# A change to a kernel

A Trainium2 kernel in raw Bass. Each change is traced through the code before it is run; then its result is given, and at the end why.

## The inputs

From the reference program:

~~~python
D_MODEL = 1024
BATCH = 1
SEQ = 256
DEPTH = 2
GRID_W = 64
N_MIXERS = 4
GROUP_WIDTH = D_MODEL // N_MIXERS
HEAD_DIM = 64
Q_BLOCK = 128
EPS = 1e-6
NA_HEADS = GROUP_WIDTH // HEAD_DIM
NA_WIN_ROWS = 8
NA_WIN_COLS = 16
DIFF_HEADS = GROUP_WIDTH // HEAD_DIM
DIFF_QK_DIM = HEAD_DIM // 2
DIFF_V_DIM = HEAD_DIM
GQA_HEADS = GROUP_WIDTH // HEAD_DIM
GQA_KV_HEADS = GQA_HEADS // 2
ROPE_THETA = 10000.0
MLA_HEADS = GROUP_WIDTH // HEAD_DIM
MLA_Q_LORA = GROUP_WIDTH
MLA_KV_LORA = GROUP_WIDTH // 2
MLA_NOPE_DIM = HEAD_DIM
MLA_ROPE_DIM = HEAD_DIM // 2
MLA_V_DIM = HEAD_DIM
D_FF = -(-8 * D_MODEL // (3 * 256)) * 256
IN_SIZES = (
    NA_HEADS * HEAD_DIM, NA_HEADS * HEAD_DIM, NA_HEADS * HEAD_DIM,
    DIFF_HEADS * 2 * DIFF_QK_DIM, DIFF_HEADS * 2 * DIFF_QK_DIM, DIFF_HEADS * DIFF_V_DIM,
    GQA_HEADS * HEAD_DIM, GQA_KV_HEADS * HEAD_DIM, GQA_KV_HEADS * HEAD_DIM,
    MLA_Q_LORA, MLA_KV_LORA, MLA_ROPE_DIM,
)
IN_WIDTH = sum(IN_SIZES)
DEPTH_2 = 4
def setup_inputs(seed=0):
    out = dict(first_inputs(seed))
    for name, value in second_inputs(seed + 1).items():
        if name != "x":
            out[name + "_2"] = value
    return out
def setup_inputs(seed=0):
    import zlib
    import numpy as np
    out = dict(_drawn_inputs(seed))
    spreads = {}
    factors = {'diff_lambda_q2': 3.355,
     'gqa_q_norm': 6.953,
     'gqa_k_norm': 6.639,
     'mla_q_norm': 5.989,
     'mla_kv_norm': 3.4,
     'nsa_q_norm_2': 8.0,
     'nsa_k_norm_2': 8.0,
     'conv_dw_b_2': 6.227,
     'conv_ln_g_2': 4.341,
     'conv_ln_b_2': 8.0,
     'moba_q_norm_2': 8.0,
     'moba_k_norm_2': 8.0}
    for name, (base, spread) in spreads.items():
        noise = np.random.default_rng([zlib.crc32(name.encode()), seed]).standard_normal(out[name].shape)
        drawn = base * np.exp(spread * noise) if base else spread * noise
        out[name] = __import__('jax').numpy.asarray(drawn.astype(out[name].dtype))
    for name, factor in factors.items():
        out[name] = (out[name] * factor).astype(out[name].dtype)
    return out
~~~

## The kernel

This version passes the check below. Parts that the changes do not touch are left out, as marked.

~~~python
import math
from contextlib import ExitStack
import numpy as np
import concourse.bass as bass
from concourse import mybir
F32 = mybir.dt.float32
F32R = mybir.dt.float32r
I32 = mybir.dt.int32
ALU = mybir.AluOpType
ACT = mybir.ActivationFunctionType
AX_X = mybir.AxisListType.X
P = 128
S, D = 256, 1024
# ... lines 14 to 18 left out
W = 512
PK = 4
# ... lines 21 to 23 left out
HD = 64
# ... lines 25 to 35 left out
TAPS = 31
CONV_PE = 6
PAIR_STEPS = 20
STEP_ORDER = (4, 12, 5, 13, 6, 7, 14, 8, 9, 15, 10, 11, 0, 1, 2, 3, 16, 17, 18, 19)
TURN_LAG = 3
# ... lines 41 to 47 stand in the diff
PADDED = S + TAPS + 2
SHIFTED = S + 4 * (LAGS - 1)
LAYERS = [("A", 0), ("A", 1), ("nsa", 0), ("sb", 1), ("conv", 2), ("moba", 3)]
def rope_tables(pos, width):
    half = width // 2
# ... lines 53 to 58 left out
def constant_tables():
# ... lines 60 to 62 left out
    row, col = t // GRID, t % GRID
    both = {"ident": np.eye(P), "ones": np.ones((P, P))}
    c1, s1 = rope_tables(row, HD // 2)
# ... lines 66 to 69 left out
    first = {
# ... lines 71 to 73 left out
        "df_scale": np.array([[32.0 ** -0.5 / df_slope(2 * a + p // HD) for a in range(2)] for p in range(P)]),
        "gq_cos": tiles(np.concatenate([c1, c2], 1)), "gq_sin": tiles(np.concatenate([s1, s2], 1)),
# ... lines 76 to 81 left out
        "before": tiles(np.where(t[:, None] < t[None, :], 0.0, NEG))[:, np.r_[0:S, S + P:2 * S]],
# ... lines 83 to 95 left out
class Piece:
    def __init__(self, index, slot, parts):
        self.index, self.slot, self.parts = index, slot, parts
        self.floats = sum(kt * n for _, kt, n, _ in parts)
        self.before = -1
# ... lines 101 to 111 left out
        p.before = self.holder.get(p.slot, -1)
# ... lines 113 to 118 left out
    def __init__(self, kind, counts=None, chunks=None, out=None, gain=None, layer=None, post=None,
                 row=None, l=None, uq=None, ukv=None, cmp=None, variant=None,
                 first=None, n=None, per=None, ups=None, downs=None, kt=None):
        self.kind, self.counts = kind, counts or {}
        self.chunks, self.out, self.gain, self.layer, self.post = chunks, out, gain, layer, post
        self.order = None
        self.mix = None
        self.then = None
        self.opens = None
        self.before = None
        self.row, self.l, self.uq, self.ukv, self.cmp = row, l, uq, ukv, cmp
# ... lines 130 to 137 left out
        for k0 in range(0, kt_all, PK):
# ... lines 139 to 143 left out
    ph = Phase("gemm", chunks=chunks, out=out)
    if out == "proj":
        ph.counts = {"evac_a": len(chunks), "evac_d": len(chunks)}
    elif out == "gated":
        ph.counts = {"pad_ready": 1, "tap_tr": 1, "tap_evac": 1, "evac_a": len(chunks) // 2, "evac_d": len(chunks) // 2}
    elif out == "y":
        ph.counts = {"tile_done": len(chunks), "y_sq": TT * len(chunks), "x_written": 2 * TT}
    else:
        ph.counts = {"x_written": TT * len(chunks)}
# ... lines 153 to 165 left out
    for index, (kind, l) in enumerate(LAYERS):
# ... lines 167 to 296 left out
def first_second_block(nc, A, out, conv_rows, where_both, where_first, where_second):
    plan, phases = make_plan(A)
    with ExitStack() as ctx:
        def sb(name, shape, dt=F32):
# ... lines 301 to 303 left out
        sem = {name: ctx.enter_context(nc.semaphore(name)) for name in SEMS}
# ... lines 305 to 315 left out
        prob = sb("prob", [P, 4, TT, S])
        probT = sb("probT", [P, 2, TT * S])
# ... lines 318 to 349 left out
        tr = ps("tr", [P, 2, W])
# ... lines 351 to 363 left out
        def c1(name):
            a, b = where_first[name]
            return region[:, 2048 + a:2048 + b]
# ... lines 367 to 419 left out
        def unit(q, k, outs, bias=None, scale=1.0, gate=None, pair=None, causal=False):
            return dict(q=q, k=k, outs=outs, bias=bias, scale=scale, gate=gate, pair=pair,
# ... lines 422 to 424 left out
        def scores_of(slot):
            return prob[:, slot, :, :].rearrange("p t s -> p (t s)")
        def turn_index(j):
            return JOBS_EARLY + j if j < STEPS_EARLY else JOBS_A + j
# ... lines 429 to 434 left out
        def pair_steps():
            steps = []
            def pair(heads, bias=None, scale=1.0, diff=None):
                for qt in range(TT):
                    steps.append(dict(qt=qt, heads=heads, bias=bias and [b[:, S * qt:S * qt + S] for b in bias],
                                      scale=scale, diff=diff))
# ... lines 441 to 443 left out
            for t in range(2):
                pair([head(half_rows(t, HD * u, HD), half_rows(2 + t, HD * u, HD), col("na_v") + HD * (2 * t + u), HD * u, t)
                      for u in range(2)], bias=[na_bias[:, 2 * t + u, :] for u in range(2)], scale=float(HD) ** -0.5)
            for hh in range(DF_H):
                t, row = hh // 2, 64 * (hh % 2)
                pair([dict(q=half_rows(4 + t, row + 32 * m, 32), k=half_rows(6 + t, row + 32 * m, 32),
                           v=[proj[:, kt, col("df_v") + HD * hh:col("df_v") + HD * hh + HD] for kt in range(TT)])
                      for m in range(2)], bias=[c1("dist")] * 2, scale=df_slope(hh), diff=hh)
# ... lines 452 to 466 left out
        def units_nsa():
            us = []
            for hh in NSA_ORDER:
                g = hh // 4
                for b in range(2):
# ... lines 472 to 474 left out
                    us.append(unit(tiles[:, hh, :], tiles[:, (10, 12)[b] + g, :], outs, bias=c2("causal"), causal=True,
                                   scale=float(HD2) ** -0.5, gate=gates[:, :, 8 * (b + 1) + hh], pair=(("open", "inner") if hh % 2 == 0 else ("open", "close"))[b]))
            return us
        def units_moba():
# ... lines 479 to 483 left out
            return [unit(tiles[:, hh, :], tiles[:, H2 + hh, :], outs(hh), bias=c2("causal"), causal=True,
                         scale=float(HD2) ** -0.5, pair="halves") for hh in range(H2)]
        x_tap = h[:, 0, 0:CMP_L * GROUPS * N_CMP]
        c_keyT = h[:, 0, 960:990]
        c_valueT = h[:, 0, 990:1020]
        c_score = h[:, 1, 0:240].rearrange("p (a n) -> p a n", n=N_CMP)
        c_raw = [tiles[0:2 * N_CMP, 16 + b, 0:HD2] for b in range(2)]
# ... lines 491 to 497 stand in the diff
        gq_t2 = [h[:, 1, 384 * t:384 * t + 384].rearrange("p (h c) -> p h c", c=HD) for t in range(TT)]
        head_tab = [post_gain[:, 512 * j:512 * j + 512] for j in range(2)] + \
                   [probT[:, j, :] for j in range(2)]
        head_sq = [prob[:, 2 * t:2 * t + 2, :, :].rearrange("p a t s -> p (a t s)") for t in range(TT)]
        rope_tmp = h[:, 1, :]
# ... lines 503 to 523 left out
        rooms = [prob[:, :, :, :].rearrange("p a t s -> p (a t s)"), h[:, :, :].rearrange("p t d -> p (t d)"),
                 probT[:, :, :].rearrange("p a s -> p (a s)"), post_gain[:, :],
# ... lines 526 to 535 left out
        stacked = [a.rearrange("p (q s) -> p q s", q=4) for a in
                   [flat[:, 20 * S - STACK:20 * S], prob[:, :, :, :].rearrange("p a t s -> p (a t s)")[:, 0:STACK],
                    proj[:, 0, 1536:1536 + STACK], proj[:, 1, 1536:1536 + STACK]]]
        lag_weights = [a.rearrange("p (q j c) -> p q j c", q=4, j=LAGS) for a in
                       [h[:, 0, :], h[:, 1, :], probT[:, :, :].rearrange("p a s -> p (a s)"), post_gain[:, :],
# ... lines 541 to 548 left out
        def jobs_for(kind):
            def two(c, w=P, step=P):
                return [proj[:, t, c + step * i:c + step * i + w] for i in range(2) for t in range(TT)]
            if kind == "A":
                one = [proj[:, t, col("gq_k"):col("gq_k") + P] for t in range(TT)]
                ks = [[kcat[:, t, 2 * j + i, :] for i in range(2) for t in range(TT)] for j in range(2)]
                return [(two(col("df_q")), tiles[:, 4:6, :], 1.0), (two(col("df_k")), tiles[:, 6:8, :], 1.0),
                        (two(col("gq_q")), tiles[:, 8:10, :], -float(HD) ** -0.5), (one, tiles[:, 10:11, :], 1.0),
                        (two(2048, 96, 96), tiles[0:96, 11:13, :], -96.0 ** -0.5),
                        (two(2048 + 192, 96, 96), tiles[0:96, 13:15, :], -96.0 ** -0.5),
                        (ks[0], tiles[0:96, 15:17, :], 1.0), (ks[1], tiles[0:96, 17:19, :], 1.0),
                        (two(col("na_q")), tiles[:, 0:2, :], 1.0), (two(col("na_k")), tiles[:, 2:4, :], 1.0)]
            qs = [(two(2 * P * j), tiles[:, 2 * j:2 * j + 2, :], 1.0) for j in range(4)]
            if kind == "nsa":
                return qs + [(two(c), tiles[:, 8 + 2 * j:10 + 2 * j, :], 1.0)
                             for j, c in enumerate((1024, 1536, 2048, 1280))]
            if kind == "sb":
                qs = [(src, dst, float(HD2) ** -0.5) for src, dst, _ in qs]
            return qs + [(two(D + 2 * P * j), tiles[:, H2 + 2 * j:H2 + 2 * j + 2, :], 1.0) for j in range(4)]
# ... lines 568 to 575 left out
        def _(sp):
            def load(ps_, i=None):
# ... lines 578 to 580 left out
                for j, (at, kt, n, (what, w, *where)) in enumerate(p0.parts):
                    if what == "taps":
                        src = w[where[0]:where[0] + 16].rearrange("l p n -> p l n")
                    else:
                        k0 = along(i, ps_, lambda p: p.parts[j][3][2])
# ... lines 586 to 648 left out
        def _(pool):
            n = Tally()
            done = [0]
            def link(ins):
                done[0] += 1
                ins.then_inc(sem["pool_step"], 1)
                pool.wait_ge(sem["pool_step"], done[0])
            def gq_rotate(ph):
                pool.wait_ge(sem["gq_root"], n["gq_root"] + 1)
                for t in range(TT):
# ... lines 659 to 676 left out
                    ins = nc.gpsimd.tensor_tensor(gq[t][:, 4:6, :], t1[:, 4:6, :], t2[:, 4:6, :], ALU.add)
                    if t < TT - 1:
                        link(ins)
                ins.then_inc(sem["gq_prep"], 1)
            def ml_rotate(ph):
# ... lines 682 to 696 left out
                for t in range(TT):
                    k = bc(proj[:, t, 2432:2464].unsqueeze(1), [P, ML_H, 32])
                    ins = nc.gpsimd.tensor_copy(kcat[:, t, :, HD:HD + 32], k)
                    if t < TT - 1:
                        link(ins)
                ins.then_inc(sem["ml_prep"], 1)
# ... lines 703 to 715 left out
            def conv_stacks():
# ... lines 717 to 720 left out
                pool.wait_ge(sem["pt_evac"], n["pt_evac"] + 2)
# ... lines 722 to 725 left out
                pool.wait_ge(sem["pt_evac"], n["pt_evac"] + 3)
# ... lines 727 to 767 left out
        def _(act):
# ... lines 769 to 771 left out
            def link(ins):
                steps_done[0] += 1
                ins.then_inc(sem["act_step"], 1)
                act.wait_ge(sem["act_step"], steps_done[0])
            def split_hi(ps_, i=None):
# ... lines 777 to 780 left out
                nc.scalar.activation(w_hi[:, p0.slot, 0:p0.floats], raw[:, p0.slot, 0:p0.floats], ACT.Copy)\
                    .then_inc(sem["hi_ready"], 1)
            def split_next(k=2):
                for _ in range(k):
                    if split_at[0] < len(plan.pieces):
                        split_hi([plan.pieces[split_at[0]]])
                        split_at[0] += 1
            def norm(ph):
                for k in range(KT):
# ... lines 790 to 792 left out
                    nc.scalar.activation(hT_hi[:, k, :], norm_bank(k // 2)[:, S * (k % 2):S * (k % 2) + S], ACT.Copy,
                                         scale=g).then_inc(sem["hT_hi"], 1)
# ... lines 795 to 799 left out
                if ph.post is not None:
# ... lines 801 to 804 left out
            def gemm(ph):
                for i, (n0, w, pieces) in enumerate(ph.chunks):
                    if ph.mix is not None and (ph.mix.kind, i) == ("nsa", 5):
                        nsa_ahead(ph.mix)
                    else:
                        split_next()
                    if ph.mix is not None and (ph.mix.kind, i) == ("nsa", 3):
                        cmp_raw(ph.mix, 1)
                        cmp_hi(ph.mix, 0)
                        heads_scale("nsa", 1)
                    if ph.out == "x":
                        continue
                    if ph.out == "y":
                        act.wait_ge(sem["tile_done"], n["tile_done"] + i + 1)
                        y_square(sum_bank(ph, i, 0), 0, i)
                        act.wait_ge(sem["piece_used"], pieces[-1][0] + 1)
                        y_square(sum_bank(ph, i, 1), 1, i)
                        continue
                    if ph.out == "gated":
# ... lines 824 to 841 stand in the diff
                                         scale=norm_rstd[:, 0:1]).then_inc(sem["evac_a"], 1)
                    if ph.mix is not None and ph.mix.kind == "nsa":
                        nc.scalar.activation(proj[:, 1, n0:n0 + w], sum_bank(ph, i, 1)[:, 0:w], ACT.Copy,
                                             scale=norm_rstd[:, 1:2]).then_inc(sem["evac_d"], 1)
                    if ph.mix is not None and (ph.mix.kind, i) in between:
                        act.wait_ge(sem["evac_a"], n["evac_a"] + i + 1)
                        act.wait_ge(sem["evac_d"], n["evac_d"] + i + 1)
                        between[ph.mix.kind, i](ph.mix)
            def rows_padded(j, base):
                act.wait_ge(sem["pt_ready"], base + j + 1)
                nc.scalar.activation(padded_rows(j), pairs(tr[:, j % 2, :]), ACT.Copy).then_inc(sem["pt_evac"], 1)
            def gated(ph, i, n0, w, pieces):
                if i == 0:
                    act.wait_ge(sem["tap_tr"], n["tap_tr"] + 1)
                    taps = up[:, 0, 0:4 * LAGS * KT].rearrange("p (q j k) -> p q j k", q=4, j=LAGS)
                    nc.scalar.activation(lag_taps, taps[:, :, :, 0:CONV_PE], ACT.Copy).then_inc(sem["tap_evac"], 1)
                if i == 2:
                    act.wait_ge(sem["pad_ready"], n["pad_ready"] + 1)
                    for j in range(2):
                        rows_padded(j, n["pt_ready"])
# ... lines 862 to 867 left out
                for t in range(TT):
                    ins = nc.scalar.activation(proj[:, t, D:D + w], sum_bank(ph, i, t), ACT.Sigmoid,
                                               scale=norm_rstd[:, t:t + 1])
                ins.then_inc(sem["evac_a"], 1)
            def vectors_out(slabs, turned):
                act.wait_ge(sem["vec_tr"], turned)
                for s in slabs:
                    nc.scalar.activation(vecT[:, s, 0:VEC_ROWS[s]], tr[:, 0, P * s:P * s + VEC_ROWS[s]], ACT.Copy)\
                        .then_inc(sem["vec_evac"], 1)
                act.wait_ge(sem["vec_evac"], slabs[-1] + 1)
            def evac_job(j, dst, scale, base):
                act.wait_ge(sem["pt_ready"], base + j + 1)
                src = tr[0:dst.shape[0], j % 2, 0:dst.shape[1] * S].rearrange("p (a s) -> p a s", s=S)
                nc.scalar.activation(dst, src, ACT.Copy, scale=scale).then_inc(sem["pt_evac"], 1)
            def heads_square(kind, s):
                views, heads, cols, _ = head_set(kind, s)
# ... lines 884 to 887 left out
            def heads_scale(kind, s):
                views, heads, cols, _ = head_set(kind, s)
                act.wait_ge(sem["heads_root"], n["heads_root"] + s + 1)
                for t in range(TT):
                    for j in range(heads):
                        v = views[t][:, j, :] if heads != 4 else views[t][:, j // 2, j % 2, :]
                        ins = nc.scalar.activation(v, v, ACT.Copy, scale=rstd[:, cols[t] + j:cols[t] + j + 1])
                    ins.then_inc(sem["heads_scaled"], 1)
            def nsa_job(jj, j):
                act.wait_ge(sem["pt_ready"], n["pt_ready"] + jj + 1)
                src = tr[:, jj % 2, :].rearrange("p (a s) -> p a s", s=S)
                nc.scalar.activation(jobs_for("nsa")[j][1], src, ACT.Copy).then_inc(sem["pt_evac"], 1)
            def cmp_hi(ph, b):
# ... lines 901 to 903 left out
                nc.scalar.activation(aux_hi[:, 0:960], x_tap, ACT.Copy).then_inc(sem["aux_hi"], 1)
            def cmp_out(ph, b):
                act.wait_ge(sem["cmp_tr"], n["cmp_tr"] + 2 - b)
                nc.scalar.activation((c_keyT, c_valueT)[b], up[:, b, HD2:HD2 + 30], ACT.Copy)\
                    .then_inc(sem["cmp_evac"], 1)
            def cmp_raw(ph, b):
                act.wait_ge(sem["piece_used"], ph.cmp[b][1] + 1)
                nc.scalar.activation(c_raw[b], up[0:30, b, 0:HD2], ACT.Copy).then_inc(sem["cmp_raw"], 1)
# ... lines 912 to 915 left out
            def nsa_2(ph):
                split_next()
                nsa_job(1, 4)
                heads_square("nsa", 1)
            def nsa_ahead(ph):
                cmp_out(ph, 1)
                cmp_raw(ph, 0)
                split_next()
# ... lines 924 to 933 left out
            def A_1(ph):
                if ph.l == 0:
                    vectors_out((1, 2, 3), 2)
                for k in range(3):
                    act.wait_ge(sem["aux_tr"], n["aux_tr"] + (1 if k < 2 else 2))
                    g = 96 + 2 * ph.l + k if k < 2 else 100 + ph.l
# ... lines 940 to 946 stand in the diff
                nc.scalar.activation(proj[:, 0, A_IN:A_IN + W], tr[:, 0, :], ACT.Copy).then_inc(sem["lat_a"], 1)
            def A_3(ph):
                act.wait_ge(sem["lat_a"], n["lat_a"] + 2)
                act.wait_ge(sem["lat_d"], n["lat_d"] + 2)
                for t in range(TT):
                    kv = proj[:, t, A_IN:A_IN + W].rearrange("p (h c) -> p h c", h=ML_H)
                    nc.scalar.activation(kcat[:, t, :, 0:HD], kv[:, :, 0:HD], ACT.Copy).then_inc(sem["kcat_a"], 1)
                act.wait_ge(sem["lam_ready"], n["lam_ready"] + 1)
                nc.scalar.activation(lam[:, 0:2], lam[:, 2:4], ACT.Exp).then_inc(sem["lam_exp"], 1)
            def nsa_4(ph):
                split_next()
                heads_square("nsa", 2)
            def sb_turned(j0):
                for j in range(j0, j0 + 4):
                    _, dst, scale = jobs_for("sb")[j]
                    evac_job(j, dst, scale, n["pt_ready"])
            between = {("sb", 2): lambda ph: sb_turned(0), ("sb", 4): lambda ph: sb_turned(4),
# ... lines 964 to 967 left out
                       ("mixA", 0): A_0, ("mixA", 1): A_1, ("mixA", 2): A_2, ("mixA", 3): A_3}
            def unit_pipeline(us, jobs, extra={}):
                with_T = [i for i, u in enumerate(us) if u["pair"] != 0]
                for i in range(len(us) + 3):
                    if i < len(us):
# ... lines 973 to 975 left out
                        for qt in range(TT):
                            c, cols = 2 * slot + qt, score_columns(u, qt)
                            dst = scores_of(slot)[:, cols]
                            src = dst if u["bias"] is not None else up[:, i % 2, cols]
                            nc.scalar.activation(dst, src, ACT.Exp, bias=nmx[:, c:c + 1],
                                                 scale=u["scale"], accum_out=den[:, c:c + 1]).then_inc(sem["p_exp"], 1)
                    if i >= 2 and (i - 2) in with_T:
                        j = with_T.index(i - 2)
                        act.wait_ge(sem["pt_ready"], n["pt_ready"] + jobs + j + 1)
# ... lines 985 to 987 left out
                        nc.scalar.activation(probT[:, j % 2, 0:width], tr[:, (jobs + j) % 2, 0:width], ACT.Copy)\
                            .then_inc(sem["pt_evac"], 1)
                    if i in extra:
                        extra[i]()
            def mix_out_hi(ks, n_o):
                act.wait_ge(sem["o_done"], n["o_done"] + n_o)
                for k in ks:
                    nc.scalar.activation(hT_hi[:, k, :], accT[:, k, :], ACT.Copy).then_inc(sem["hT_hi"], 1)
            def pair_exp(step, i):
                slot = i % 4
                act.wait_ge(sem["s_max"], n["s_max"] + i + 1)
                for u in range(2):
                    c, dst = 2 * slot + u, prob[:, slot, u, :]
                    src = dst if step["bias"] is not None else pair_bank(i, u)
                    nc.scalar.activation(dst, src, ACT.Exp, bias=nmx[:, c:c + 1], scale=-1.0,
                                         accum_out=den[:, c:c + 1]).then_inc(sem["p_exp"], 1)
            def mix_A(ph):
                def pair_out_hi(ks):
                    for k in ks:
                        nc.scalar.activation(hT_hi[:, k, :], accT[:, O_PLACE[k], :], ACT.Copy).then_inc(sem["hT_hi"], 1)
                steps = pair_steps()
                for i in range(STEPS_EARLY, len(steps) + TURN_LAG + 1):
                    if i < len(steps):
                        pair_exp(steps[i], i)
                    if 0 <= i - TURN_LAG < len(steps):
                        j = i - TURN_LAG
                        width = S if steps[j]["diff"] is not None else 2 * S
                        act.wait_ge(sem["pt_ready"], n["pt_ready"] + turn_index(j) + 1)
                        if j >= 2:
                            act.wait_ge(sem["o_done"], n["o_done"] + j - 1)
                        nc.scalar.activation(probT[:, j % 2, 0:width], tr[:, j % 2, 0:width], ACT.Copy)\
                            .then_inc(sem["pt_evac"], 1)
                    if i == STEPS_EARLY + TURN_LAG - 1:
                        for j in range(JOBS_EARLY, JOBS_A):
                            _, dst, scale = jobs_for("A")[j]
# ... lines 1023 to 1026 left out
                    if i == DF_LAST + 5:
                        act.wait_ge(sem["o_done"], n["o_done"] + DF_LAST + 1)
                        nc.scalar.activation(h[:, 0, 0:512], acc[:, 1, :], ACT.Copy).then_inc(sem["od_taken"], 1)
# ... lines 1030 to 1038 left out
            def mix_nsa(ph):
                for jj in range(4, 6):
                    nsa_job(jj, jj - 2)
                act.wait_ge(sem["pt_ready"], n["pt_ready"] + 7)
                nc.scalar.activation(c_value[0:N_CMP, :], tr[0:N_CMP, 0, 0:2 * HD2], ACT.Copy)\
                    .then_inc(sem["pt_evac"], 1)
# ... lines 1045 to 1047 left out
                nc.scalar.activation(gates, proj[:, :, 2560:2584], ACT.Exp, scale=-1.0).then_inc(sem["gate_exp"], 1)
                def c_exp():
                    act.wait_ge(sem["c_sub"], n["c_sub"] + 1)
                    nc.scalar.activation(c_score, c_score, ACT.Exp, scale=float(HD2) ** -0.5).then_inc(sem["c_exp"], 1)
# ... lines 1052 to 1091 left out
            def mix_conv(ph):
# ... lines 1093 to 1102 left out
                for k in range(KT + 1):
# ... lines 1104 to 1107 left out
                    if k >= 1:
                        act.wait_ge(sem["silu_ready"], n["silu_ready"] + k)
                        nc.scalar.activation(hT_hi[:, k - 1, :], silu[:, k - 1, :], ACT.Copy).then_inc(sem["hT_hi"], 1)
# ... lines 1111 to 1177 left out
        def _(dve):
# ... lines 1179 to 1181 left out
            def link(ins):
                done[0] += 1
                ins.then_inc(sem["dve_step"], 1)
                dve.wait_ge(sem["dve_step"], done[0])
            def mark(ins):
                done[0] += 1
                ins.then_inc(sem["dve_step"], 1)
# ... lines 1189 to 1194 left out
            def split_next(k=2):
                for _ in range(k):
                    if split_at[0] < len(plan.pieces):
                        split_lo([plan.pieces[split_at[0]]])
                        split_at[0] += 1
            def root(dst, sums, width, a=None, t=None):
                a, t = newton[:, 0:dst.shape[1]] if a is None else a, sums if t is None else t
# ... lines 1202 to 1228 left out
            def gemm(ph):
                dve.wait_ge(sem["rstd_ready"], n["rstd_ready"])
                for i, (n0, w, pieces) in enumerate(ph.chunks):
                    if ph.mix is not None and (ph.mix.kind, i) == ("nsa", 5):
                        for t in range(TT):
                            heads_rope("nsa", 2, t)
                    else:
                        split_next()
                    if ph.mix is not None and (ph.mix.kind, i) == ("nsa", 3):
                        dve.wait_ge(sem["piece_used"], ph.mix.cmp[1][1] + 1)
                        cmp_lo(0)
                        heads_rope("nsa", 1, 0)
                    if ph.out == "y":
# ... lines 1242 to 1244 left out
                                y_gain(ph, sum_bank(ph, i, t), t, i)
                        if i == len(ph.chunks) - 1:
                            add_y(lambda: y_gain(ph, sum_bank(ph, i, 1), 1, i))
                        continue
                    if ph.out == "x" and i == 1:
# ... lines 1250 to 1255 stand in the diff
                    if ph.out == "gated":
                        dve.wait_ge(sem["evac_a"], n["evac_a"] + (i + 1) // 2)
                        for t in range(TT):
                            ins = nc.vector.scalar_tensor_tensor(
                                out=proj[:, t, n0:n0 + w], in0=sum_bank(ph, i, t), scalar=norm_rstd[:, t:t + 1],
                                in1=proj[:, t, D:D + w], op0=ALU.mult, op1=ALU.mult)
                        ins.then_inc(sem["evac_d"], 1)
                        continue
                    if ph.mix is not None and ph.mix.kind == "nsa":
# ... lines 1265 to 1272 left out
                    if ph.mix is not None and (ph.mix.kind, i) in between:
                        dve.wait_ge(sem["evac_d"], n["evac_d"] + i + 1)
                        between[ph.mix.kind, i](ph.mix)
# ... lines 1276 to 1292 left out
            def unit_pipeline(us, extra={}):
                for i in range(len(us) + 3):
                    if i < len(us):
                        u, slot = us[i], i % 4
                        dve.wait_ge(sem["s_ready"], n["s_ready"] + i + 1)
                        sc = up[:, i % 2, :]
                        c = slice(2 * slot, 2 * slot + 2)
                        if u["bias"] is not None:
# ... lines 1301 to 1310 left out
                        nc.vector.tensor_scalar(nmx[:, c], mx[:, c], -u["scale"], None, ALU.mult)\
                            .then_inc(sem["s_max"], 1)
                    if 1 <= i <= len(us):
# ... lines 1314 to 1317 left out
                        if u["gate"] is not None:
# ... lines 1319 to 1321 left out
                        for qt in range(TT):
# ... lines 1323 to 1326 left out
                            elif u["pair"] == 1:
                                nc.vector.scalar_tensor_tensor(out=pq, in0=pq, scalar=r, in1=prob[:, (i - 2) % 4, qt, :],
# ... lines 1329 to 1341 left out
            def A_0(ph):
# ... lines 1343 to 1346 left out
                for t in range(TT):
                    for a, b, r in ((2048, 2304, 12 + t), (2304, 2432, 14 + t)):
                        ins = nc.vector.tensor_scalar(proj[:, t, a:b], proj[:, t, a:b], rstd[:, r:r + 1], None, ALU.mult)
                        if (t, a) != (TT - 1, 2304):
                            link(ins)
                ins.then_inc(sem["prep"], 1)
            def A_1(ph):
# ... lines 1354 to 1358 left out
                for k in range(3):
                    dve.wait_ge(sem["aux_hi"], n["aux_hi"] + (2 if k < 2 else 3))
                    g = 96 + 2 * ph.l + k if k < 2 else 100 + ph.l
                    nc.vector.scalar_tensor_tensor(
                        out=aux_lo[:, S * k:S * k + S], in0=tr[:, k // 2, S * (k % 2):S * (k % 2) + S],
# ... lines 1364 to 1370 stand in the diff
                nc.vector.tensor_copy(proj[:, 1, A_IN:A_IN + W], tr[:, 1, :]).then_inc(sem["lat_d"], 1)
            def A_3(ph):
                lr = lam_rows[:, ph.l, :].rearrange("p (m a c) -> p m a c", m=2, a=2)
                pr = lat_tmp[:, 768:832].rearrange("p (m c) -> p m c", m=2)
                link(nc.vector.tensor_tensor(pr, lr[:, :, 0, :], lr[:, :, 1, :], ALU.mult))
                nc.vector.tensor_reduce(lam[:, 2:4], pr, AX_X, ALU.add).then_inc(sem["lam_ready"], 1)
                dve.wait_ge(sem["na_flip"], n["na_flip"] + 1)
                mask = bc(c1("na_mask").unsqueeze(1), [P, TT, S])
# ... lines 1379 to 1393 left out
            def pair_max(step, i):
                slot = i % 4
                dve.wait_ge(sem["s_ready"], n["s_ready"] + i + 1)
                if step["bias"] is None:
                    nc.vector.tensor_reduce(nmx[:, 2 * slot:2 * slot + 2], pair_banks(i), AX_X, ALU.min)\
                        .then_inc(sem["s_max"], 1)
                else:
                    for u in range(2):
                        ins = nc.vector.tensor_tensor_reduce(
                            prob[:, slot, u, :], pair_bank(i, u), step["bias"][u], -step["scale"], -LOWEST, ALU.add,
                            ALU.min, nmx[:, 2 * slot + u:2 * slot + u + 1])
                    ins.then_inc(sem["s_max"], 1)
            def pair_scaled(step, i):
# ... lines 1407 to 1410 left out
                p0, p1 = prob[:, slot, 0, :], prob[:, slot, 1, :]
                r0, r1 = (rec[:, 2 * slot + u:2 * slot + u + 1] for u in range(2))
                if step["diff"] is not None:
# ... lines 1414 to 1459 left out
            def heads_root(kind, s):
                views, heads, cols, _ = head_set(kind, s)
# ... lines 1462 to 1467 left out
            def heads_rope(kind, s, t):
# ... lines 1469 to 1484 left out
                for a in (0, 64):
                    ins = nc.vector.tensor_tensor(part(tmp, a), part(v, 64 - a), table(128 + a, 192 + a), ALU.mult)
# ... lines 1487 to 1489 left out
            def cmp_taps(b):
# ... lines 1491 to 1493 left out
                dve.wait_ge(sem["pt_evac"], n["pt_evac"] + 2 - b)
# ... lines 1495 to 1559 left out
                    dve.wait_ge(sem["s_ready"], n["s_ready"] + i + 1)
                    nc.vector.tensor_tensor(sb_logit[i], up[:, i % 2, 0:SEEN], c2("before"), ALU.add)\
# ... lines 1562 to 1576 left out
            def mix_conv(ph):
                dve.wait_ge(sem["pad_ready"], n["pad_ready"])
                dve.wait_ge(sem["pt_evac"], n["pt_evac"] + 4)
                first, mine = done[0], KT - CONV_PE
                for j in range(TAPS):
                    for k in range(CONV_PE, KT):
                        src = u_late[:, k - EARLY, j:j + S]
                        if j == 0:
                            ins = nc.vector.tensor_scalar(conv[:, k, :], src, tap(0, k), conv_b[:, k:k + 1], ALU.mult,
                                                          ALU.add)
                        else:
                            dve.wait_ge(sem["dve_step"], first + mine * (j - 1) + k - CONV_PE + 1)
                            ins = nc.vector.scalar_tensor_tensor(out=conv[:, k, :], in0=src, scalar=tap(j, k),
                                                                 in1=conv[:, k, :], op0=ALU.mult, op1=ALU.add)
                        if (j, k) == (TAPS - 1, KT - 1):
                            ins.then_inc(sem["conv_done"], 1)
                        else:
                            ins.then_inc(sem["dve_step"], 1)
# ... lines 1595 to 1609 left out
            def ffn(ph):
# ... lines 1611 to 1613 left out
                if ph.variant == "A":
                    for t in range(TT):
                        ins = nc.vector.tensor_scalar(rstd_diag[:, P * t:P * t + P], ident, norm_rstd[:, t:t + 1], None,
                                                      ALU.mult)
                    ins.then_inc(sem["diag_ready"], 1)
# ... lines 1619 to 1682 left out
            todo = {"norm": norm, "gemm": gemm, "mixA": mix_A, "nsa": mix_nsa, "sb": mix_sb,
                    "conv": mix_conv, "moba": mix_moba, "ffn": ffn}
            for index, ph in enumerate(phases):
                todo[ph.kind](ph)
                if index == 0:
                    split_next(1)
                n.advance(ph)
        @block.tensor
        def _(pe):
# ... lines 1692 to 1704 left out
            def norm(ph):
                if ph.before == "x":
                    return
                if ph.before is None:
# ... lines 1709 to 1712 left out
                if ph.layer is None:
# ... lines 1714 to 1718 left out
            def keep_clock(bank, count):
                for _ in range(count):
# ... lines 1721 to 1727 left out
            def gemm(ph):
                place = {k: j for j, k in enumerate(ph.order or range(KT))}
                for i, (n0, w, pieces) in enumerate(ph.chunks):
# ... lines 1731 to 1738 left out
                    for p, k0, kt in pieces:
# ... lines 1740 to 1742 left out
                        for t in range(TT):
                            for k in range(kt):
                                kk = k0 + k
# ... lines 1746 to 1748 left out
                                             hT_lo[:, kk, P * t:P * t + P], whi[:, k, :], wlo[:, k, :],
                                             kk == 0, kk == KT - 1)
                            if ph.out == "y" and t == 0 and p == pieces[-1][0]:
                                last.then_inc(sem["tile_done"], 1)
                            if ph.opens is not None and ph.opens.before is not None and (i, k0, t) == (0, 0, 0):
# ... lines 1754 to 1759 stand in the diff
                        if ph.out == "gated" and (i, k0) == (0, 0):
                            lag_turn()
                        if ph.out == "gated" and (i, k0) == (2, 0):
                            pe.wait_ge(sem["evac_d"], n["evac_d"] + 1)
                            pe.wait_ge(sem["tap_evac"], n["tap_evac"] + 1)
                            for j in range(2):
                                rows_turn(j, n["pt_evac"])
                        if ph.mix is not None and (ph.mix.kind, i, k0) == ("nsa", 5, 0):
                            pe.wait_ge(sem["prep"], n["prep"] + 4)
                            for jj in range(2, 4):
                                job(jj, jobs_for("nsa")[jj - 2][0], n["pt_evac"])
                            cmp_turn(0)
                    if ph.mix is not None and (ph.mix.kind, i) in between:
                        between[ph.mix.kind, i](ph.mix)
            def jobs_early():
# ... lines 1775 to 1790 stand in the diff
                                            start=True, stop=True)
                last.then_inc(sem["s_ready"], 1)
            def lag_turn():
                pe.wait_ge(sem["pad_ready"], n["pad_ready"] + 1)
                pe.wait_ge(sem["hT_lo"], n["hT_lo"])
# ... lines 1796 to 1801 left out
            def rows_turn(j, base):
                job(j, [proj[:, t, P * (2 * j + i):P * (2 * j + i) + P] for i in range(2) for t in range(TT)], base)
            def job(j, src, base):
                if j >= 2:
                    pe.wait_ge(sem["pt_evac"], base + j - 1)
                for b, ap in enumerate(src):
                    last = nc.tensor.transpose(tr[0:ap.shape[1], j % 2, P * b:P * b + P], ap, ident)
                last.then_inc(sem["pt_ready"], 1)
# ... lines 1810 to 1821 left out
            def nsa_1(ph):
                pe.wait_ge(sem["evac_a"], n["evac_a"] + 1)
                pe.wait_ge(sem["evac_d"], n["evac_d"] + 1)
                job(0, jobs_for("nsa")[7][0], n["pt_evac"])
# ... lines 1826 to 1828 left out
            def nsa_2(ph):
                pe.wait_ge(sem["prep"], n["prep"] + 2)
                job(1, jobs_for("nsa")[4][0], n["pt_evac"])
                cmp_product(ph, 1)
            def turn_vectors(slabs, landed, count):
                pe.wait_ge(sem[landed], count)
                for s in slabs:
                    w = VEC_ROWS[s]
                    last = nc.tensor.transpose(tr[:, 0, P * s:P * s + w], vec_rows[s][0:w, :], ident[0:w, 0:w])
# ... lines 1838 to 1841 left out
            def A_1(ph):
# ... lines 1843 to 1846 left out
                for k in range(3):
                    for t in range(TT):
                        c = 2048 + P * k
                        last = nc.tensor.transpose(tr[:, k // 2, S * (k % 2) + P * t:S * (k % 2) + P * t + P],
# ... lines 1851 to 1853 left out
            def A_2(ph):
                pe.wait_ge(sem["aux_lo"], n["aux_lo"] + 3)
                for p, ks, w, bank in ((ph.uq, (0, 1), 384, up), (ph.ukv, (2,), W, tr)):
# ... lines 1857 to 1881 left out
            def unit_pipeline(us, jobs, extra={}):
                with_T = [i for i, u in enumerate(us) if u["pair"] != 0]
                for i in range(len(us) + 3):
# ... lines 1885 to 1894 left out
                        last.then_inc(sem["s_ready"], 1)
                    if i >= 2 and (i - 2) in with_T:
                        j = with_T.index(i - 2)
                        pe.wait_ge(sem["p_norm"], n["p_norm"] + 2 * (j + 1))
                        if jobs + j >= 2:
                            pe.wait_ge(sem["pt_evac"], n["pt_evac"] + jobs + j - 1)
# ... lines 1901 to 1910 left out
                        last.then_inc(sem["pt_ready"], 1)
                    if i >= 3 and (i - 3) in with_T:
                        j = with_T.index(i - 3)
                        u = us[i - 3]
                        pe.wait_ge(sem["pt_evac"], n["pt_evac"] + jobs + j + 1)
# ... lines 1916 to 1934 left out
            def mix_A(ph):
# ... lines 1936 to 1949 left out
                for i in range(STEPS_EARLY, len(steps) + TURN_LAG + 1):
# ... lines 1951 to 1957 left out
                    if 0 <= i - TURN_LAG < len(steps):
                        j = i - TURN_LAG
                        pe.wait_ge(sem["pt_evac"], n["pt_evac"] + turn_index(j) - 1)
# ... lines 1961 to 1967 left out
                        last.then_inc(sem["pt_ready"], 1)
# ... lines 1969 to 1972 left out
                    if i > TURN_LAG:
                        j = i - TURN_LAG - 1
                        step = steps[j]
                        pe.wait_ge(sem["pt_evac"], n["pt_evac"] + turn_index(j) + 1)
# ... lines 1977 to 1991 left out
            def mix_nsa(ph):
# ... lines 1993 to 1999 left out
                pe.wait_ge(sem["pt_evac"], n["pt_evac"] + 5)
# ... lines 2001 to 2003 left out
                last.then_inc(sem["pt_ready"], 1)
                pe.wait_ge(sem["evac_a"], n["evac_a"])
                pe.wait_ge(sem["evac_d"], n["evac_d"])
                pe.wait_ge(sem["pt_evac"], n["pt_evac"] + 6)
# ... lines 2008 to 2017 left out
                pe.wait_ge(sem["pt_evac"], n["pt_evac"] + 9)
# ... lines 2019 to 2033 left out
            def mix_moba(ph):
# ... lines 2035 to 2041 left out
                pe.wait_ge(sem["pt_evac"], n["pt_evac"] + 8)
                unit_pipeline(units_moba(), 8)
            def mix_sb(ph):
                pe.wait_ge(sem["pt_evac"], n["pt_evac"] + 8)
# ... lines 2046 to 2051 left out
                        .then_inc(sem["s_ready"], 1)
# ... lines 2053 to 2184 left out
def kernel(**inputs):
# ... lines 2186 to 2189 left out
    arrays, A = {}, {}
    given = {name: np.ascontiguousarray(a) for name, a in inputs.items()}
    given.update(zip(("both", "first", "second"), (t[0] for t in tables)))
    for name, a in given.items():
        arrays["in_" + name] = a
        A[name] = nc.dram_tensor("in_" + name, list(a.shape), mybir.dt.from_np(a.dtype), kind="ExternalInput").ap()
# ... lines 2196 to 2200 left out
~~~

## The check

Each version is built for the chip and then run in the instruction-level simulator with its race detector on. The run must end, and the outputs must be finite and agree with the reference within bounds. A version can fail by a data race, a semaphore race, a deadlock, NaN or inf, wrong values, a read of memory that it has not written, or a refusal by the build. The simulator fills memory that was never written with NaN and refuses most reads of bytes that still belong to an earlier tile. The race detector takes semaphore waits and drains, with what follows from them, as order. Queue order serves between TensorE's matmuls and transposes, except in the row-tile case below; on another engine it does not order a compute instruction's write after an earlier compute instruction's read, whatever the distance. It also counts as data races, when nothing orders them, two engines on one PSUM bank and 32-partition quadrant, reads included; two matmuls from different row tiles of one tiling mode into one bank and quadrant; and two Pool instructions in which different Q7 cores both read or both write the same 16 partitions, the cores being counted from each operand's start partition. A wait on an engine's compute instruction covers its earlier compute instructions. Most reads of SBUF or PSUM bytes last written under another tensor's name are refused, padding included.

## Change 1, to the kernel above

~~~diff
--- before.py
+++ after.py
@@ -41,7 +41,7 @@
 NA_LAST, DF_LAST, GQ_LAST = (max(STEP_ORDER.index(i) for i in range(a, b)) for a, b in ((0, 4), (4, 12), (12, 16)))
 NA_FIRST, ML_FIRST = (min(STEP_ORDER.index(i) for i in range(a, a + 4)) for a in (0, 16))
 STEPS_EARLY = 2
-JOBS_EARLY, JOBS_A = 8, 10
+JOBS_LATENT, JOBS_EARLY, JOBS_A = 4, 8, 10
 EARLY = 4
 QUAD = 32
 LAGS = 8
@@ -491,7 +491,7 @@
         c_value = post_gain[:, 0:256]
         c_probT = proj[0:N_CMP, :, 0:D].rearrange("p t (a s) -> p t a s", a=4)
         lat_tmp = prob[:, 2:4, :, :].rearrange("p a t s -> p (a t s)")
-        kcat = prob[:, 0:2, :, :].rearrange("p a t s -> p (a t s)")[:, 0:768]\
+        kcat = probT[:, :, :].rearrange("p a s -> p (a s)")[:, 0:768]\
             .rearrange("p (t h c) -> p t h c", t=TT, h=ML_H)
         gq = [proj[:, t, col("gq_q"):col("gq_q") + 6 * HD].rearrange("p (h c) -> p h c", c=HD) for t in range(TT)]
         gq_t1 = [h[:, 0, 384 * t:384 * t + 384].rearrange("p (h c) -> p h c", c=HD) for t in range(TT)]
@@ -824,18 +824,19 @@
                         gated(ph, i, n0, w, pieces)
                         continue
                     if ph.mix is not None and ph.mix.kind == "mixA" and i == 4:
-                        for j in range(JOBS_EARLY):
-                            _, dst, scale = jobs_for("A")[j]
-                            if j > 0:
-                                evac_job(j, dst, scale, n["pt_ready"])
-                                continue
-                            act.wait_ge(sem["pt_ready"], n["pt_ready"] + 1)
-                            for a in range(2):
-                                ins = nc.scalar.activation(dst[:, a, :], tr[:, 0, S * a:S * a + S], ACT.Copy,
-                                                           scale=c1("df_scale")[:, a:a + 1])
-                            ins.then_inc(sem["pt_evac"], 1)
+                        act.wait_ge(sem["pt_ready"], n["pt_ready"] + 1)
+                        for a in range(2):
+                            ins = nc.scalar.activation(jobs_for("A")[0][1][:, a, :], tr[:, 0, S * a:S * a + S], ACT.Copy,
+                                                       scale=c1("df_scale")[:, a:a + 1])
+                        ins.then_inc(sem["pt_evac"], 1)
+                        for j in range(1, JOBS_LATENT):
+                            evac_job(j, *jobs_for("A")[j][1:], n["pt_ready"])
                         for j in range(STEPS_EARLY):
                             pair_exp(pair_steps()[j], j)
+                        for j in range(JOBS_LATENT, JOBS_EARLY):
+                            evac_job(j, *jobs_for("A")[j][1:], n["pt_ready"])
+                    if ph.mix is not None and (ph.mix.kind, i) == ("mixA", 2):
+                        split_next(1)
                     act.wait_ge(sem["piece_used"], pieces[-1][0] + 1)
                     act.wait_ge(sem["rstd_ready"], n["rstd_ready"])
                     nc.scalar.activation(proj[:, 0, n0:n0 + w], sum_bank(ph, i, 0)[:, 0:w], ACT.Copy,
@@ -940,7 +941,7 @@
                     nc.scalar.activation(aux_hi[:, S * k:S * k + S], tr[:, k // 2, S * (k % 2):S * (k % 2) + S],
                                          ACT.Copy, scale=gain_col[:, g:g + 1]).then_inc(sem["aux_hi"], 1)
             def A_2(ph):
-                split_next()
+                split_next(1)
                 act.wait_ge(sem["piece_used"], ph.uq + 1)
                 nc.scalar.activation(proj[:, 0, 2048:2432], up[:, 0, 0:384], ACT.Copy).then_inc(sem["lat_a"], 1)
                 act.wait_ge(sem["piece_used"], ph.ukv + 1)
@@ -1250,6 +1251,8 @@
                         turned_lo(ph.then, range(KT // 2))
                     if ph.mix is not None and ph.mix.kind == "mixA" and i == 4:
                         steps_early(ph.mix.l)
+                    if ph.mix is not None and (ph.mix.kind, i) == ("mixA", 2):
+                        split_next(1)
                     dve.wait_ge(sem["piece_used"], pieces[-1][0] + 1)
                     if ph.out == "gated" and n0 >= D:
                         continue
@@ -1364,7 +1367,7 @@
                         scalar=gain_col[:, g:g + 1], in1=f32(aux_hi[:, S * k:S * k + S]), op0=ALU.mult,
                         op1=ALU.subtract).then_inc(sem["aux_lo"], 1)
             def A_2(ph):
-                split_next()
+                split_next(1)
                 dve.wait_ge(sem["piece_used"], ph.uq + 1)
                 nc.vector.tensor_copy(proj[:, 1, 2048:2432], up[:, 1, 0:384]).then_inc(sem["lat_d"], 1)
                 dve.wait_ge(sem["piece_used"], ph.ukv + 1)
@@ -1754,6 +1757,8 @@
                                 second_half()
                             if ph.out == "x" and (i, k0, t) == (1, PK, 0):
                                 first_half()
+                            if ph.mix is not None and ph.mix.kind == "mixA" and (i, k0, t) == (4, PK, 0):
+                                jobs_latent()
                         last.then_inc(sem["piece_used"], 1)
                         if ph.mix is not None and ph.mix.kind == "mixA" and (i, k0) == (4, 0):
                             jobs_early()
@@ -1775,16 +1780,18 @@
                 pe.wait_ge(sem["na_ready"], n["na_ready"] + NA_H)
                 pe.wait_ge(sem["evac_a"], n["evac_a"] + 4)
                 pe.wait_ge(sem["evac_d"], n["evac_d"] + 4)
-                for j in range(JOBS_EARLY):
+                for j in range(JOBS_LATENT):
                     if j == 2:
                         pe.wait_ge(sem["gq_prep"], n["gq_prep"] + 1)
-                    if j == 4:
-                        pe.wait_ge(sem["ml_prep"], n["ml_prep"] + 1)
-                        pe.wait_ge(sem["kcat_a"], n["kcat_a"] + 2)
                     job(j, jobs_for("A")[j][0], n["pt_evac"])
                 for i in range(STEPS_EARLY):
                     pe.wait_ge(sem["pt_evac"], n["pt_evac"] + 2 * (i + 1))
                     pair_scores(pair_steps()[i], i)
+            def jobs_latent():
+                pe.wait_ge(sem["ml_prep"], n["ml_prep"] + 1)
+                pe.wait_ge(sem["kcat_a"], n["kcat_a"] + 2)
+                for j in range(JOBS_LATENT, JOBS_EARLY):
+                    job(j, jobs_for("A")[j][0], n["pt_evac"])
             def pair_scores(step, i):
                 for u, head in enumerate(step["heads"]):
                     last = nc.tensor.matmul(pair_bank(i, u), head["q"][:, P * step["qt"]:P * step["qt"] + P], head["k"],
~~~

### Trace

1. The hunks in order.
 - Constants: `JOBS_LATENT = 4` is added; `JOBS_EARLY = 8` and `JOBS_A = 10` stay.
 - `kcat` moves from `prob[:, 0:2]` to the first 768 floats of `probT`.
 - ACT gemm, chunk 4: evacuations 0 to 3, then two `pair_exp`, then evacuations 4 to 7. Touches `tr`, `pt_evac`, `prob` slots 0 and 1, `tiles`.
 - ACT gemm, chunk 2: one extra `split_next(1)`; ACT `A_2` drops from two splits to one.
 - DVE: the same split moved in chunk 2 and `A_2`.
 - PE gemm: `jobs_latent()` after the t = 0 products of chunk 4's second piece.
 - PE `jobs_early` keeps jobs 0 to 3 and the two score steps; jobs 4 to 7, with the `ml_prep` and `kcat_a` waits, go to `jobs_latent`.

2. Shape of the new `kcat`. `probT` is `[P, 2, TT * S]` = 2 × 512 = 1024 floats per partition. The view takes 768 = 2 × 4 × 96. ACT writes columns 0:64 of each head in `A_3`; Pool writes 64:96 in `ml_rotate`. All 96 columns have a writer, under the name `probT`, and the transposes of jobs 6 and 7 read `kcat[:, t, 2 * j + i, :]` as [128, 96]. The layout is complete, and SBUF does not grow.

3. Who else writes `probT` while `kcat` lives? In `mix_A`, ACT writes `probT[:, j % 2, 0:width]` first at i = 3, j = 0, after `pt_ready` reaches base + `turn_index(0)` + 1 = 8 + 0 + 1 = 9. Increments 5 to 8 come from jobs 4 to 7 on PE. The Trainium skill's TensorE page states that matmuls start and complete in program order, so the ninth `pt_ready` follows the reads of `kcat` by jobs 6 and 7. PE in turn waited on `kcat_a` and `ml_prep` before them, which puts both writers first as well. The write after read is ordered.

4. Earlier holders of `probT`: in layer 1, could the `A_3` write overtake a read from layer 0? ACT waits on `lat_a` and `lat_d` at +2 in `A_3`; `lat_d` follows `piece_used` of `ukv`, an increment by PE after all of its earlier instructions, and PE read the former `probT`. The waits of Pool's `ml_rotate` are in omitted lines; it works on the latent projection that those same products make. `head_tab` and `rooms` also name `probT`. Their use stands in omitted lines, but `head_set` appears with "nsa", and `rooms` lists `prob` next to `probT`, so the printed lines give no new conflict.

5. With `kcat` gone from `prob[:, 0:2]`, can the early steps overwrite something that the removed waits protected? Steps 0 and 1 write slots 0 and 1. `STEP_ORDER` starts 4, 12: a differential step with bias, then a grouped-query step without. `lat_tmp` is `prob[:, 2:4]`, untouched by these slots. Step 2, the first in slot 2, has its scores issued in `mix_A`, after `jobs_latent` waited on `ml_prep`. In mixer A slots 0 and 1 have no remaining printed reader but the steps themselves.

6. The score steps and their sources. PE waits `pt_evac` +2 for step 0, whose operands are `tiles` 4:8 from jobs 0 and 1, and +4 for step 1, whose operands are `tiles` 8:11 from jobs 2 and 3. ACT delivers exactly four before `pair_exp`. Both counts are met.

7. Bank handling of `tr`. Job 4 waits for `pt_evac` +3, that is evacuation 2, the last reader of bank 0. Job 5 waits +4 (bank 1), job 6 waits +5, job 7 waits +6. ACT's `evac_job(j, ...)` waits for `pt_ready` +j+1: 5, 6, 7, 8. The sequence alternates, and the total of eight early increments is kept, so job 8 and `turn_index` still count right. `*jobs_for("A")[j][1:]` passes `dst, scale` in the argument order of `evac_job`.

8. Is there a cycle in chunk 4? ACT does its `split_next()` before the block, then evacuations 0 to 3, then `pair_exp`, which waits for `s_max`. DVE does its splits and then `steps_early`, which needs `s_ready` from PE's `jobs_early`. PE reaches `jobs_early` after the first piece. PE then needs the second piece split before `jobs_latent`. With two pieces a chunk, pieces run c0 0–1, c1 2–3, c2 4–5, `uq` 6, `ukv` 7, c3 8–9, c4 10–11. Two splits at each of chunks 0 to 4 and two around `A_2` give at least 12 by chunk 4's block, before any evacuation blocks ACT. So piece 11 is already split on ACT and DVE. `kcat_a` came from `A_3` after chunk 3, and `ml_prep` is Pool's, not hung on chunk 4's printed lines. The body of `steps_early` is left out; the steps it serves need `s_ready` and `p_exp`. No cycle.

9. The moved split. At chunk 2, six splits and any initial one are done, covering pieces 4 and 5, so PE can finish that chunk. The extra split takes piece 6 plus the initial count s; its slot holder comes earlier by the slot count. With s = 2 it is piece 8 and four slots put the holder at 4, which PE uses without help from this point. ACT and DVE move together, so `hi_ready` pairs stay matched, and after `A_2` the total is as before. The need for pieces 6 and 7 is met before PE's latent products are awaited.

10. Place of `jobs_latent` in the PE loop. It stands inside the t loop, after t = 0 of (4, PK), while the t = 1 sum stays open in its own bank. `job` writes `tr` only, with its own local `last`; the `piece_used` increment attaches to the t = 1 product. The evacuations of chunk 4 into `proj` wait for that increment, hence still come after PE's waits on `ml_prep` and `kcat_a`, so the readers of `proj[:, t, A_IN:A_IN + W]` and the sources 2048:2432 behind those semaphores stay ahead of them.

11. Late use of `tiles` 11:19. ACT now evacuates jobs 4 to 7 after the two exponentials. The latent steps 16 to 19 come last in `STEP_ORDER`; PE's turn for j waits for `pt_evac` of `turn_index(j)` − 1, at j = 1 already 8, so all eight are in long before. The pair bank could also be reused from `up`: PE waits `evac_a` and `evac_d` +4, which follow ACT's and DVE's `lat` copies, so dropping the `kcat_a` wait there opens nothing.

12. Weighing: no fault is met in the printed lines. The riskiest new access is ACT's and Pool's write of `kcat` into `probT`, overwritten by the first turned probabilities; `act.wait_ge(sem["pt_ready"], n["pt_ready"] + turn_index(j) + 1)` closes it. Residual doubt lies in the omitted `ml_rotate`, `steps_early` and `rooms` lines. The forecast is a pass.

Verdict before the run: it passes the check (chance of passing: 83 in 100).

### Result

The version passed the check. It also gave the right result on a Trainium2 chip.

## Why change 1 passed

A near version failed with a data race:

~~~text
RaceCondition: Single-core race (core 0)
WRITE(prob) without proper synchronization with prior op WRITE(prob) which is Pool instruction #44, but this WRITE is only synchronized with Pool instructions through #27.
Prior Instruction I-767 :  PL TensorCopy wait:S[pool_step]>=37 out=[dt.float32@prob_set+64:[[2048, 128], [96, 4], [1, 32]]] in=[dt.float32@proj_set+2432:[[6144, 128], [0, 4], [1, 32]]]  update:S[pool_step]++1
[cut]
~~~

From that version to this one:

~~~diff
--- before.py
+++ after.py
@@ -492,5 +492,5 @@
         c_probT = proj[0:N_CMP, :, 0:D].rearrange("p t (a s) -> p t a s", a=4)
         lat_tmp = prob[:, 2:4, :, :].rearrange("p a t s -> p (a t s)")
-        kcat = prob[:, 0:2, :, :].rearrange("p a t s -> p (a t s)")[:, 0:768]\
+        kcat = probT[:, :, :].rearrange("p a s -> p (a s)")[:, 0:768]\
             .rearrange("p (t h c) -> p t h c", t=TT, h=ML_H)
         gq = [proj[:, t, col("gq_q"):col("gq_q") + 6 * HD].rearrange("p (h c) -> p h c", c=HD) for t in range(TT)]
~~~

The change lets the two early score steps run before PE waits for the latent operands: `pe.wait_ge(sem["ml_prep"], n["ml_prep"] + 1)` moves from `jobs_early`, ahead of `pair_scores`, to `jobs_latent`, behind it. In the kernel before the change that wait also put Pool's `kcat` copies, then in `prob` slots 0 and 1, before the early steps' writes, through `s_ready`.

The near version kept `kcat` in `prob[:, 0:2]`. Its message names Pool's `TensorCopy` into `prob_set+64`, four runs of 32 spaced 96: `kcat[:, 0, :, HD:HD + 32]`, inside slot 0. The second writer is cut off; likely it is DVE's `tensor_tensor_reduce` into `prob[:, slot, u, :]` for step 0, a differential step with bias. It was ordered only through Pool #27, and the copy is #44.

Here `kcat` lies in `probT`. Its next printed writer in mixer A is ACT's turn of j = 0, which waits for nine `pt_ready`. Jobs 4 to 7 come before the ninth on PE, behind the `ml_prep` and `kcat_a` waits, so both writers and the transposes reading `kcat` are done. The rule, that unordered writes of the same bytes are a race, comes from the message and the check; PE's in-order completion comes from the Trainium skill's TensorE page.

The trace in hindsight. The forecast was right. Steps 3 and 5 decided it: step 5 asks what the removed waits protected in `prob` slots 0 and 1 and answers that `kcat` has left, and step 3 orders the new place through the ninth `pt_ready`. Step 4 on `head_tab` and `rooms`, step 8 on the piece order and `steps_early`, and step 9 on the number of slots rested on left-out lines. The pass in the simulator settles these for that run: no race over `probT` and no deadlock. The right result on the chip agrees with it.

To carry over. When a wait is moved behind work that it used to precede, list every buffer it ordered for that work, including scratch sharing the same bytes. Here a wait for PE's transpose operands also kept Pool's copies ahead of the score steps' writes to `prob`.
